# A change to a kernel

A Trainium2 kernel in Tile. Each change is traced through the code before it is run; then its result is given, and at the end why.

## The inputs

From the reference program:

~~~python
D_MODEL = 1024
BATCH = 1
SEQ = 128
DEPTH = 2
DEC_BATCH = 1
DEC_SEQ = 1024
PAST_LEN = 128
GRID_W = 64
N_ATT = (DEPTH + 1) // 2
N_CONV = DEPTH // 2
H_DIFF = 4
DH_DIFF = 64
DIFF_QK = H_DIFF * 2 * DH_DIFF
DIFF_V = H_DIFF * 2 * DH_DIFF
H_MLA = 8
Q_LORA = 256
KV_LORA = 128
QK_NOPE = 64
QK_ROPE = 32
V_MLA = 64
ATT_IN = 2 * DIFF_QK + DIFF_V + Q_LORA + KV_LORA + QK_ROPE
ATT_SPLITS = [DIFF_QK, 2 * DIFF_QK, 2 * DIFF_QK + DIFF_V, 2 * DIFF_QK + DIFF_V + Q_LORA,
              2 * DIFF_QK + DIFF_V + Q_LORA + KV_LORA]
ATT_OUT = DIFF_V + H_MLA * V_MLA
CONV_CH = 512
CONV_WIDTH = 31
POOL_CH = 512
POOL_WINDOWS = (2, 4, 8, 16)
POOL_GROUPS = len(POOL_WINDOWS)
POOL_GC = POOL_CH // POOL_GROUPS
CONV_IN = 2 * CONV_CH + POOL_CH
CONV_OUT = CONV_CH + POOL_CH
D_FF = 4 * D_MODEL
ROPE_BASE = 10000.0
Q_BLOCK = 128
NORM_EPS = 1e-5
DEEPNORM_ALPHA = (2 * DEPTH) ** 0.25
DEEPNORM_BETA = (8 * DEPTH) ** -0.25
kernel_name = 'hybrid_diffattn_mla_conformer_pool_dit'
~~~

The reference program's inputs, by name, type and shape:

~~~text
x_prompt: float32 [1, 128, 1024]
x_sample: float32 [1, 1024, 1024]
cache_diff_k: float32 [1, 1, 128, 4, 128]
cache_diff_v: float32 [1, 1, 128, 4, 128]
cache_mla_ckv: float32 [1, 1, 128, 128]
cache_mla_krope: float32 [1, 1, 128, 32]
c: float32 [1, 1024]
c_ctx: float32 [1024]
w_ada: float32 [2, 1024, 6144]
b_ada: float32 [2, 6144]
ln_mix_g: float32 [2, 1024]
ln_mix_b: float32 [2, 1024]
ln_mlp_g: float32 [2, 1024]
ln_mlp_b: float32 [2, 1024]
w_mlp_in: float32 [2, 1024, 4096]
w_mlp_out: float32 [2, 4096, 1024]
w_att_in: float32 [1, 1024, 1952]
w_uq: float32 [1, 256, 768]
w_ukv: float32 [1, 128, 1024]
q_norm_g: float32 [1, 256]
kv_norm_g: float32 [1, 128]
lam_q1: float32 [1, 64]
lam_k1: float32 [1, 64]
lam_q2: float32 [1, 64]
lam_k2: float32 [1, 64]
diff_norm_g: float32 [1, 128]
w_att_out: float32 [1, 1024, 1024]
w_conv_in: float32 [1, 1024, 1536]
conv_w: float32 [1, 31, 512]
conv_b: float32 [1, 512]
conv_norm_g: float32 [1, 512]
conv_norm_b: float32 [1, 512]
w_pool: float32 [1, 4, 128, 128]
pool_scale: float32 [1, 512]
w_conv_out: float32 [1, 1024, 1024]
~~~

## The kernel

This version passes the check below. Parts that the changes do not touch are left out, as marked.

~~~python
import math
from contextlib import ExitStack, contextmanager
import numpy as np
import concourse.bass as bass
import concourse.tile as tile
from concourse import mybir
from concourse.masks import make_identity
from concourse._compat import with_exitstack
F32 = mybir.dt.float32
F32R = mybir.dt.float32r
AF = mybir.ActivationFunctionType
ALU = mybir.AluOpType
AX = mybir.AxisListType
PSUM = bass.MemoryType.PSUM
P = 128
D = 1024
KD = D // P
# ... lines 18 to 25 left out
HD = 4
HM = 8
NK = 9
CW = 31
PADL = 15
POOLW = (2, 4, 8, 16)
def rope_table():
    def ang(pos, half):
        inv = np.float32(10000.0) ** (-np.arange(half, dtype=np.float32) / np.float32(half))
        return (pos.astype(np.float32)[:, None] * inv.astype(np.float32)[None, :]).astype(np.float32)
    t = np.arange(SEQ_S)
    row, col = t // 64, t % 64
    outs = []
    for half in (16, 8):
        r, c = ang(row, half).astype(np.float64), ang(col, half).astype(np.float64)
        outs.append(np.concatenate([np.cos(r), np.cos(r), np.cos(c), np.cos(c)], 1))
        outs.append(np.concatenate([-np.sin(r), np.sin(r), -np.sin(c), np.sin(c)], 1))
    return np.concatenate(outs, 1).astype(np.float32)
def pool_table():
    out = np.zeros((4, 4, 8), np.float32)
    for g, w in enumerate(POOLW):
        for e, (n, t0) in enumerate(((SEQ_S, 0), (SEQ_S, SEQ_S - 8), (P, 0), (P, P - 8))):
            t = np.arange(t0, t0 + 8)
            lo = np.maximum(t - w // 2, 0)
# ... lines 50 to 56 stand in the diff
    PE, ACT, DVE, POOL, SP = nc.tensor, nc.scalar, nc.vector, nc.gpsimd, nc.sync
    ST = {"a": ACT, "p": POOL, "s": SP}[CFG["st"]]
    LD = {"a": ACT, "p": POOL, "s": SP}[CFG["ld"]]
    dbg = dbg or {}
    def hi(eng, out, src):
        if eng == "a":
            ACT.copy(out, src)
        elif eng == "p":
            POOL.tensor_scalar(out, src, 1.0, 0.0, op0=ALU.mult, op1=ALU.add)
        else:
            DVE.tensor_copy(out, src)
    def lo(eng, out, src, h):
        e = POOL if eng == "p" else DVE
        e.tensor_tensor(out=out, in0=src, in1=h.bitcast(F32), op=ALU.subtract)
    def mm3(ps, l, r, start, stop):
        PE.matmul(ps, l[0], r[0], start=start, stop=False)
        PE.matmul(ps, l[0], r[1], start=False, stop=False)
        PE.matmul(ps, l[1], r[0], start=False, stop=stop)
    def dram(name, shape):
        return tc.dram_tile(shape, F32, name=name)
    class Pipe:
        def __init__(self):
            self.gens = []
        def add(self, g, skip=0):
            if next(g, self) is not self:
                self.gens.append([g, skip])
        def step(self):
            left = []
            for it in self.gens:
                if it[1] > 0:
                    it[1] -= 1
                elif next(it[0], self) is self:
                    continue
# ... lines 90 to 94 left out
    def run_all(g):
        for _ in g:
            pass
    class Order:
# ... lines 99 to 101 left out
        def __init__(self, bufs, rings={}):
            self.free = dict(bufs)
            self.rings = {r: dict(slots=[True] * n, next=0) for r, n in rings.items()}
            self.ops = []
        def slots(self, b):
# ... lines 107 to 109 left out
            return name, r, [(r["next"] + i) % size for i in range(min(n, size))], (r["next"] + n) % size
# ... lines 111 to 120 left out
        def take(self, op):
            for b in op["take"]:
                if b in self.free:
                    self.free[b] -= 1
                else:
                    name, r, op[b if isinstance(b, str) else b[0]], r["next"] = self.slots(b)
# ... lines 127 to 135 left out
        def add(self, eng, ns, fn, deps=(), take=(), give=(), prio=None):
# ... lines 137 to 144 left out
        def emit(self, spare=None):
# ... lines 146 to 150 left out
            while left:
# ... lines 152 to 156 left out
                for e, ops in todo.items():
                    if until[e] > now:
                        later.append(until[e])
                        continue
                    for op in ops[: self.AHEAD]:
                        at = self.ready(op)
                        if at is None:
                            continue
                        if at > now:
                            later.append(at)
                            continue
                        if any(b in short for b in op["take"]) or not self.has(op):
                            short.update(op["take"])
                            continue
# ... lines 171 to 173 left out
                    else:
                        op = spare and spare(e, now)
                        if not op:
                            continue
# ... lines 178 to 184 left out
                assert left == 0 or later and now < 10 ** 6, "no step can go on"
# ... lines 186 to 192 left out
    const = ctx.enter_context(tc.tile_pool(name="const", bufs=1))
    big = ctx.enter_context(tc.tile_pool(name="big", bufs=6))
    rawp = ctx.enter_context(tc.tile_pool(name="rawp", bufs=2))
    def raw_tile(name):
        return rawp.tile([P, 1024], F32, tag="raw", name=name)
    def phase(es, side):
        def mk(nm, b, **k):
            if "space" not in k:
                k["side"] = side
            return es.enter_context(tc.tile_pool(name=nm, bufs=b, reuse_waits="tile", **k))
        return mk
    wcount = [0]
    def load_w(src, pool, mid=None, engs=("a", "v"), name="w"):
        n = wcount[0]
        wcount[0] += 1
        raw = raw_tile(f"raw{n}")
        dst = raw if mid is None else raw.rearrange("p (m n) -> p m n", m=mid)
        SP.dma_start(out=dst, in_=src)
        w = pool.tile([P, 2, 1024], F32R, tag="w", name=f"{name}{n}")
        hi(engs[0], w[:, 0], raw)
        lo(engs[1], w[:, 1], raw, w[:, 0])
        return w
    ident = const.tile([P, P], F32, name="ident")
    make_identity(nc, ident)
# ... lines 217 to 221 left out
    convw = const.tile([P, 4, CW], F32, name="convw")
    cs = const.tile([P, KD, 2], F32, name="cs")
    pick = const.tile([P, 2, 2], F32R, name="pick")
    mods = {}
    for l in range(2):
        for s in (0, 1, 3, 4):
            mods[l, s] = const.tile([P, 2, KD], F32, name=f"mod{l}{s}")
    lam = const.tile([P, 1], F32, name="lam")
    gate_d = {(l, s): dram(f"gate{l}{s}", [2, D]) for l in range(2) for s in (2, 5)}
    xres_d = dram("xres", [NT, P, D])
    COL = {}
    def setup_cond(sp, pst):
        rows = sp.tile([16, P], F32, name="crow")
        for i, name in enumerate(("c", "c_ctx")):
            src = a[name]
            src = src if len(src.shape) == 1 else src.rearrange("x n -> (x n)")
            SP.dma_start(out=rows[8 * i : 8 * i + 8, :], in_=src.rearrange("(r p) -> r p", p=P))
        ps = pst.tile([P, 512], F32, tag="t", name="pscrow")
        PE.transpose(ps[:, :16], rows, ident[:16, :16])
        ACT.activation(cs, ps[:, :16].rearrange("p (c k) -> p k c", c=2), AF.Silu)
        pk = sp.tile([P, 2, 2], F32, name="pk")
        DVE.memset(pk, 0.0)
        for c in range(2):
            DVE.memset(pk[:, c, c : c + 1], 1.0)
# ... lines 246 to 253 stand in the diff
            r = 0
            for name, n in ls:
                src = a[name]
                src = src if len(src.shape) == 1 else src.rearrange("x n -> (x n)")
                SP.dma_start(out=rows[r : r + n, :], in_=src.rearrange("(r p) -> r p", p=P))
                COL[name] = (i, r)
                r += n
                yield
            ps = pst.tile([P, 512], F32, tag="t", name=f"psrow{i}")
            PE.transpose(ps[:, :r], rows[:r, :], ident[:r, :r])
            DVE.tensor_copy(vecs[:, i, :r], ps[:, :r])
        cw = sp.tile([P, 512], F32, name="cw")
        SP.dma_start(out=cw[:CW, :], in_=a["conv_w"][0])
        ps = pst.tile([P, 512], F32, tag="t", name="pscw")
        for i in range(4):
            PE.transpose(ps[:, i * P : i * P + CW], cw[:CW, i * P : (i + 1) * P], ident[:CW, :CW])
        DVE.tensor_copy(convw, ps.rearrange("p (g n) -> p g n", g=4)[:, :, :CW])
        yield
        lq = sp.tile([P, 4, 64], F32, name="lq")
        for j, n in enumerate(("lam_q1", "lam_k1", "lam_q2", "lam_k2")):
            SP.dma_start(out=lq[:, j, :], in_=a[n][0].partition_broadcast(P))
            yield
        lpr = sp.tile([P, 2, 64], F32, name="lpr")
        DVE.tensor_tensor(out=lpr, in0=lq[:, 0::2, :], in1=lq[:, 1::2, :], op=ALU.mult)
        ls = sp.tile([P, 2], F32, name="ls")
        DVE.tensor_reduce(out=ls, in_=lpr, axis=AX.X, op=ALU.add)
        le = sp.tile([P, 2], F32, name="le")
        ACT.activation(le, ls, AF.Exp)
        DVE.tensor_tensor(out=lam, in0=le[:, 0:1], in1=le[:, 1:2], op=ALU.subtract)
        DVE.tensor_scalar(lam, lam, float(LAM_INIT), None, op0=ALU.add)
    def vec(name, k=0, n=1):
        i, r = COL[name]
        return vecs[:, i, r + k : r + k + n]
    gm = {}
    def ada(l, s, h, sp, psm, pst, engs, raws=None, rb=3, ab_=1, between=None):
        c0 = s * D + h * 512
        def raw_half(name):
            return raws.tile([P, 1024], F32, tag="raw", bufs=rb, name=name) if raws else raw_tile(name)
        on_pe = [k for k in range(KD) if engs[2 * k % len(engs)] == "t"]
        off_pe = [k for k in range(KD) if k not in on_pe]
        if on_pe:
            ps = psm[0].tile([P, 512], F32, tag=psm[1], name=f"ada{l}{s}{h}")
        if off_pe:
            acc = sp.tile([P, 2, 512], F32, tag="w", bufs=ab_, name=f"acc{l}{s}{h}")
        for k2 in range(4):
            i = wcount[0]
            wcount[0] += 1
            raw = raw_half(f"raw{i}")
            SP.dma_start(out=raw.rearrange("p (m n) -> p m n", m=2),
                         in_=a["w_ada"][l, k2 * 256 : (k2 + 1) * 256, c0 : c0 + 512].rearrange("(m p) n -> p m n", p=P))
            for _ in range(CFG["bt"]) if between else ():
                next(between, None)
            for m in range(2):
                k = 2 * k2 + m
                rv = raw[:, m * 512 : (m + 1) * 512]
                if k in on_pe:
                    PE.matmul(ps[:2, :], cs[:, k, :], rv, start=k == on_pe[0], stop=k == on_pe[-1] and not off_pe)
                    continue
                for c in range(2):
                    w, e = cs[:, k, c : c + 1], engs[(2 * k + c) % len(engs)]
                    if k == off_pe[0]:
                        (POOL if e == "p" else DVE).tensor_scalar(acc[:, c], rv, w, 0.0, op0=ALU.mult, op1=ALU.add)
                    elif e == "v":
                        DVE.scalar_tensor_tensor(out=acc[:, c], in0=rv, scalar=w, in1=acc[:, c], op0=ALU.mult, op1=ALU.add)
                    else:
                        t = sp.tile([P, 512], F32, tag="am", bufs=ab_, name=f"at{l}{s}{h}{k}{c}")
                        if e == "a":
                            ACT.activation(t, rv, AF.Copy, scale=w)
                        else:
                            POOL.tensor_scalar(t, rv, w, 0.0, op0=ALU.mult, op1=ALU.add)
                        POOL.tensor_tensor(out=acc[:, c], in0=acc[:, c], in1=t, op=ALU.add)
        yield
        if not on_pe:
            ps = psm[0].tile([P, 512], F32, tag=psm[1], name=f"ada{l}{s}{h}")
        for c in range(2) if off_pe else ():
            parts = raw_half(f"ap{l}{s}{h}{c}").rearrange("p (i n) -> p i n", i=2).bitcast(F32R)
            hi("a", parts[:, 0], acc[:, c])
            lo(CFG["qe"][2], parts[:, 1], acc[:, c], parts[:, 0])
            for i in range(2):
                PE.matmul(ps[:2, :], pick[:, c, :], parts[:, i], start=c == 0 and i == 0 and not on_pe, stop=c == 1 and i == 1)
        am = sp.tile([P, 512], F32, tag="am", bufs=ab_, name=f"am{l}{s}{h}")[:2]
        hi(CFG["qe"][3], am, ps[:2, :])
        yield
        pt = pst[0].tile([P, 512], F32, tag=pst[1], name=f"adat{l}{s}{h}")
        for k in range(4):
            PE.transpose(pt[:, k * 2 : k * 2 + 2], am[:, k * P : (k + 1) * P], ident[:2, :2])
        if (l, s) not in mods and (l, s) not in gm:
            gm[l, s] = sp.tile([P, 2, KD], F32, tag="gm", name=f"gm{l}{s}")
        mt = mods.get((l, s), gm.get((l, s)))
        b = vec("b_ada", l * 48 + s * KD + 4 * h, 4).unsqueeze(1).broadcast_to([P, 2, 4])
        DVE.tensor_tensor(out=mt[:, :, 4 * h : 4 * h + 4], in0=pt[:, :8].rearrange("p (k c) -> p c k", k=4), in1=b, op=ALU.add)
        if (l, s) in gate_d and h == 1:
            pg = pst[0].tile([P, 512], F32, tag=pst[1], name=f"gt{l}{s}")
            PE.transpose(pg[:16, :P], mt.rearrange("p c k -> p (c k)"), ident)
# ... lines 348 to 353 stand in the diff
        B = const.tile([P, 2, KD], F32, name=f"B{key}")
        DVE.tensor_scalar(A, mods[l, s_sc], 1.0, None, op0=ALU.add)
        if ln is None:
            B = mods[l, s_sh]
        else:
            g = vec(ln[0], ln[2] * KD, KD).unsqueeze(1).broadcast_to([P, 2, KD])
            b = vec(ln[1], ln[2] * KD, KD).unsqueeze(1).broadcast_to([P, 2, KD])
            DVE.tensor_tensor(out=B, in0=A, in1=b, op=ALU.mult)
            DVE.tensor_tensor(out=B, in0=B, in1=mods[l, s_sh], op=ALU.add)
            DVE.tensor_tensor(out=A, in0=A, in1=g, op=ALU.mult)
        ab[key] = (A, B)
    def make_xm(key, n, src, tmp, pst, engs=("p", "v"), xb=3):
        A, B = ab[key]
        xh = big.tile([P, KD, 384], F32R, tag="big", name=f"xh_{key}{n}")
        xl = big.tile([P, KD, 384], F32R, tag="big", name=f"xl_{key}{n}")
        segs = [(0, 384, 0)] if n < 2 else [(0, 256, 0), (256, 384, 1)]
        for k in range(KD):
            ps = pst.tile([P, 512], F32, tag="t", name=f"xt_{key}{n}{k}")
            for j in range(3):
                PE.transpose(ps[:, j * P : (j + 1) * P], src[3 * n + j][:, k * P : (k + 1) * P], ident)
            t = tmp.tile([P, 384], F32, tag="xt", bufs=xb, name=f"xm_{key}{n}{k}")
            for s0, s1, c in segs:
                ACT.activation(t[:, s0:s1], ps[:, s0:s1], AF.Identity, scale=A[:, c, k : k + 1], bias=B[:, c, k : k + 1])
            hi(engs[0], xh[:, k, :], t)
            lo(engs[1], xl[:, k, :], t, xh[:, k, :])
# ... lines 379 to 383 left out
        st = sp.tile([P, 2, 6], F32, tag="bst", name=f"bst{i}")
# ... lines 385 to 392 left out
    def norm_tile(r, sp, i, on_act=False):
# ... lines 394 to 400 left out
    def load_bc(dst, src_row):
        SP.dma_start(out=dst, in_=src_row.partition_broadcast(P))
# ... lines 403 to 421 left out
    def rope(out, src, tab, nh, d, t, tmp, tag, lo_eng="p"):
# ... lines 423 to 425 left out
        cos = tab[:, t, 0, :].unsqueeze(1).broadcast_to([P, nh, d])
        DVE.tensor_tensor(out=t1, in0=src, in1=cos, op=ALU.mult)
# ... lines 428 to 430 left out
        for f in range(2):
            DVE.tensor_tensor(out=tv[:, :, :, f, :], in0=sv[:, :, :, 1 - f, :],
                              in1=sin[:, :, f, :].unsqueeze(1).broadcast_to([P, nh, 2, h]), op=ALU.mult)
        POOL.tensor_tensor(out=out, in0=t1, in1=t2, op=ALU.add)
    def load_section(wpl, c0, n, raws=None, engs=("a", "v")):
        out = []
        for k2 in range(4):
            i = wcount[0]
            wcount[0] += 1
            raw = raws.tile([P, 1024], F32, tag="raw", bufs=8, name=f"raw{i}") if raws else raw_tile(f"raw{i}")
            rv = raw.rearrange("p (m n) -> p m n", m=2)[:, :, :n]
            SP.dma_start(out=rv, in_=a["w_att_in"][0][k2 * 256 : (k2 + 1) * 256, c0 : c0 + n].rearrange("(m p) n -> p m n", p=P))
            for m in range(2):
                w = wpl.tile([P, 2, 512], F32R, tag="w", name=f"wa{i}{m}")
                hi(engs[0], w[:, 0, :n], rv[:, m])
                lo(engs[1], w[:, 1, :n], rv[:, m], w[:, 0, :n])
                out.append(w)
        return out
    def att_in_phase(x, es, wpl, ws):
        with es:
# ... lines 451 to 455 left out
            late = phase(first, "left")("ai_late", 1)
            psm = pool("ai_psm", 2, space=PSUM)
# ... lines 458 to 464 left out
            SP.dma_start(out=tab64, in_=rt[:, :, 0:128].rearrange("p t (c n) -> p t c n", c=2))
            SP.dma_start(out=tab32, in_=rt[:, :, 128:192].rearrange("p t (c n) -> p t c n", c=2))
            wuq = late.tile([P, 2, 2, 768], F32R, name="wuq")
            for k in range(2):
                raw = tmp.tile([P, 1024], F32, tag="qs", name=f"rawuq{k}")
                SP.dma_start(out=raw[:, :768], in_=a["w_uq"][0, k * P : (k + 1) * P, :])
                hi("a", wuq[:, 0, k, :], raw[:, :768])
                lo("v", wuq[:, 1, k, :], raw[:, :768], wuq[:, 0, k, :])
            wkv = late.tile([P, 2, 2, 512], F32R, name="wkv")
            raw = raw_tile("rawukv")
            SP.dma_start(out=raw, in_=a["w_ukv"][0])
            rv = raw.rearrange("p (h two e) -> p two h e", two=2, e=64)
            for j in range(2):
                hv = wkv[:, 0, j, :].rearrange("p (h e) -> p h e", e=64)
                ACT.copy(hv, rv[:, j])
                DVE.tensor_tensor(out=wkv[:, 1, j, :].rearrange("p (h e) -> p h e", e=64), in0=rv[:, j],
# ... lines 481 to 483 left out
            load_bc(kvg_bc, a["kv_norm_g"][0])
            def tok_cols(t):
                return t * P if t < NS else TOK
            def mla_v(t, slot):
                c0 = {**{i: i * P for i in range(NS)}, "ctx": SEQ_S, "prompt": TOK}[slot]
                ps = psu.tile([P, 512], F32, tag="mm", name=f"mv{slot}")
                mm3(ps, [ckvT[:, i, c0 : c0 + P] for i in range(2)], [wkv[:, i, 1, :] for i in range(2)], True, True)
                if slot == "prompt":
                    vmp = tmp.tile([P, 512], F32, tag="stg", bufs=CFG["stg"], name="vmp")
# ... lines 493 to 505 left out
            SP.dma_start(out=cc, in_=a["cache_mla_ckv"][0, 0])
            ck = tmp.tile([P, 512], F32, tag="stg", bufs=CFG["stg"], name="ck")
            SP.dma_start(out=ck, in_=a["cache_diff_k"][0, 0].rearrange("t h d -> t (h d)"))
            cv = tmp.tile([P, 512], F32, tag="stg", bufs=CFG["stg"], name="cv")
            SP.dma_start(out=cv, in_=a["cache_diff_v"][0, 0].rearrange("t h d -> t (h d)"))
            ps = pst.tile([P, 512], F32, tag="t", name="pscc")
            PE.transpose(ps[:, :P], cc, ident)
            evac2(ps[:, :P], ckvT[:, 0, SEQ_S:TOK], ckvT[:, 1, SEQ_S:TOK])
            ps = pst.tile([P, 512], F32, tag="t", name="psck")
            for h in range(HD):
                PE.transpose(ps[:, h * P : (h + 1) * P], ck[:, h * P : (h + 1) * P], ident)
            kc = tmp.tile([P, 512], F32, tag="stg", bufs=CFG["stg"], name="kc")
# ... lines 518 to 528 left out
            SP.dma_start(out=kp0[:, 64:96], in_=a["cache_mla_krope"][0, 0])
            ps = pst.tile([P, 512], F32, tag="t", name="pskp")
            PE.transpose(ps[:, :P], kp0, ident)
            kp_out(ps[64:, :P], SEQ_S)
            kpp = late.tile([P, P], F32, name="kpp")
            def project(ws, t, n, name):
                ps = (psu if name == "sec_q" and t % 2 else psm).tile([P, 512], F32, tag="mm", name=f"{name}{t}")
                for k in range(KD):
                    mm3(ps[:, :n], xop(x, t, k), [ws[k][:, i, :n] for i in range(2)], k == 0, k == KD - 1)
                return ps
            def sec_a(t, ps):
# ... lines 540 to 551 left out
                if t < NS:
                    kpv = tmp.tile([P, 32], F32, tag="kpv", name=f"kpv{t}")
                    DVE.tensor_copy(kpv, ps[:, 384:416])
                    rope(an[:, 480:512].unsqueeze(1), kpv.unsqueeze(1), tab32, 1, 32, t, tmp, "kp")
# ... lines 556 to 562 left out
                pt = pst.tile([P, 512], F32, tag="t", name=f"sat{t}")
                for j in range(4):
                    PE.transpose(pt[:, j * P : (j + 1) * P], an[:, j * P : (j + 1) * P], ident)
                cq = early.tile([P, 2, 256], F32R, tag="cq", bufs=1, name=f"cq{t}")
                for j in range(2):
                    g = vec("q_norm_g", j)
                    pv = pt[:, j * P : (j + 1) * P]
# ... lines 570 to 574 left out
                g = vec("kv_norm_g")
                ch = ckvT[:, 0, c0 : c0 + P]
                ACT.activation(ch, pt[:, 256:384], AF.Copy, scale=g)
                DVE.scalar_tensor_tensor(out=ckvT[:, 1, c0 : c0 + P], in0=pt[:, 256:384], scalar=g, in1=ch.bitcast(F32),
                                         op0=ALU.mult, op1=ALU.subtract)
                if t < NS:
                    kp_out(pt[64:, 384:512], c0)
                else:
                    DVE.tensor_copy(kpp[64:, :], pt[64:, 384:512])
                yield
                qs = tmp.tile([P, HM, P], F32, tag="qs", name=f"qs{t}")
                for hf in range(2):
                    pq = psu.tile([P, 512], F32, tag="mm", name=f"uq{t}{hf}")
                    for k in range(2):
                        mm3(pq[:, :384], [cq[:, i, k * P : (k + 1) * P] for i in range(2)],
                            [wuq[:, i, k, hf * 384 : (hf + 1) * 384] for i in range(2)], k == 0, k == 1)
                    ACT.activation(qs[:, hf * 4 : hf * 4 + 4, 0:96], pq[:, :384].rearrange("p (h e) -> p h e", h=4), AF.Copy, scale=-(96 ** -0.5))
# ... lines 592 to 597 left out
                for hf in range(2):
                    pq = pst.tile([P, 512], F32, tag="t", name=f"qmt{t}{hf}")
                    for h in range(4):
                        PE.transpose(pq[:, h * P : (h + 1) * P], qs[:, hf * 4 + h, :], ident)
                    if t < NS:
                        st = tmp.tile([P, 4, 2, P], F32R, tag="stgv", name=f"qms{t}{hf}")
                        evac2(pq.rearrange("p (h n) -> p h n", h=4), st[:, :, 0, :], st[:, :, 1, :])
                        for i in range(2):
                            ST.dma_start(out=qm_d[:, hf * 4 : hf * 4 + 4, i, t * P : (t + 1) * P], in_=st[:, :, i, :].bitcast(F32))
                    else:
                        st = tmp.tile([P, 512], F32, tag="stg", bufs=CFG["stg"], name=f"qmp{hf}")
                        ACT.copy(st, pq)
# ... lines 610 to 623 left out
            def tr_out(st, dst, t, nm):
                n = st.shape[1]
                for g in range(n // 4):
                    pt = pst.tile([P, 512], F32, tag="t", name=f"{nm}t{t}{g}")
                    for j in range(4):
                        PE.transpose(pt[:, j * P : (j + 1) * P], st[:, g * 4 + j, :], ident)
                    so = tmp.tile([P, 4, P], F32, tag="stg", bufs=CFG["stg"], name=f"{nm}o{t}{g}")
                    hi("a" if g == 0 or nm == "q" and CFG["qe"][1] == "a" else "v", so, pt.rearrange("p (j n) -> p j n", j=4))
                    ST.dma_start(out=dst[:, g * 4 : g * 4 + 4, t * P : (t + 1) * P], in_=so)
            def split_qk(rop, t, nm):
                st = tmp.tile([P, 8, P], F32, tag="qs", name=f"{nm}s{t}")
                hv = st[:, :, 0:64].bitcast(F32R)
                hi("a", hv, rop)
                POOL.tensor_tensor(out=st[:, :, 64:128], in0=rop, in1=st[:, :, 0:64], op=ALU.subtract)
                return st
            def sec_k(t, ps):
# ... lines 640 to 645 left out
                else:
                    kp = tmp.tile([P, 512], F32, tag="stg", bufs=CFG["stg"], name="kprm")
# ... lines 648 to 651 left out
            def prompt_tr(src, slot):
                pt = pst.tile([P, 512], F32, tag="t", name=f"prt{slot}")
                for j in range(4):
                    PE.transpose(pt[:, j * P : (j + 1) * P], src[:, j * P : (j + 1) * P], ident)
                so = tmp.tile([P, 512], F32, tag="stg", bufs=CFG["stg"], name=f"pro{slot}")
                DVE.tensor_copy(so, pt)
                ST.dma_start(out=pd_d[:, slot, :], in_=so)
            def sec_v(t, ps):
# ... lines 660 to 663 left out
                else:
                    vp = tmp.tile([P, 512], F32, tag="stg", bufs=CFG["stg"], name="vprm")
                    ACT.copy(vp, ps)
                    ST.dma_start(out=o["new_diff_v"][0, 0].rearrange("t h d -> t (h d)"), in_=vp)
                    ST.dma_start(out=pd_d[:, 2, :], in_=vp)
                yield
            def sec_q(t, ps):
                qv = qx.tile([P, 512], F32, tag="qraw", name=f"qraw{t}")
                ACT.activation(qv, ps, AF.Copy, scale=-0.125)
                if t < NS:
                    rq = tmp.tile([P, 8, 64], F32, tag="rop", name=f"rq{t}")
                    rope(rq, qv.rearrange("p (h d) -> p h d", d=64), tab64, 8, 64, t, tmp, "q")
                    st = split_qk(rq, t, "q")
                yield
                if t < NS:
                    pt = pst.tile([P, 512], F32, tag="t", name=f"qrt{t}")
                    for j in range(4):
                        PE.transpose(pt[:, j * P : (j + 1) * P], qv[:, j * P : (j + 1) * P], ident)
                    so = qx.tile([P, 4, P], F32, tag="qro", name=f"qro{t}")
                    hi(CFG["qe"][0], so, pt.rearrange("p (j n) -> p j n", j=4))
# ... lines 684 to 687 left out
            def mla_k(pair):
                cols = slice(pair * P, (pair + 1) * P)
                lw = [wkv[:, i, 0, cols] for i in range(2)]
                for n in range(3):
                    ps = psu.tile([P, 512], F32, tag="mm", name=f"mk{pair}{n}")
# ... lines 693 to 697 left out
                ps = psu.tile([P, 512], F32, tag="mm", name=f"mkp{pair}")
# ... lines 699 to 705 left out
            ws = run(ws, 512, sec_k, (1024, 512), lambda i: mla_k(CFG["mk"].index(i)) if i in CFG["mk"] else None)
            first.close()
            qx = pool("ai_qx", CFG["qx"])
            mid = pool("ai_mid", 1)
            raws = pool("ai_raw", CFG["wa"])
            halves = [(s_, h_) for s_ in (2, 3, 4) for h_ in range(2)]
            def ada_at(i):
                if i in CFG["hp"]:
                    pipe.add(ada(0, *halves.pop(0), mid, (psa, "t"), (psa, "t"), CFG["ae"][1], raws, CFG["wa"], CFG["ab"]), CFG["al"])
# ... lines 715 to 717 left out
            make_ab("f0", 0, 3, 4, ("ln_mix_g", "ln_mix_b", 0))
    def attention_phase():
        ot = [[big.tile([P, KD, 384], F32R, tag="big", name=f"o{part}{n}") for part in range(2)] for n in range(3)]
        with ExitStack() as es:
# ... lines 722 to 725 left out
            vp = pool("at_v", 2)
# ... lines 727 to 731 left out
            def o_parts(k, rows, tok0, n, eh, el, f32src):
                done = 0
                while done < n:
                    c, off = divmod(tok0 + done, 384)
# ... lines 736 to 745 left out
            DVE.tensor_scalar(dg, vec("diff_norm_g"), 1.0 - LAM_INIT, None, op0=ALU.mult)
# ... lines 747 to 789 left out
            class Prompt:
# ... lines 791 to 793 left out
                        self.st = sp.tile([P, 3, 8], F32, tag="pst", bufs=2, name=f"pst{self.nm}")
# ... lines 795 to 814 left out
                def attend_plan(self, od, pr, w, g, rows, give):
                    def tr():
                        self.pt = pst.tile([P, 512], F32, tag="t", name=f"pt{self.nm}{g}")
# ... lines 818 to 832 left out
            class PromptDiff(Prompt):
# ... lines 834 to 844 left out
                def plan(self, od, pr, after):
# ... lines 846 to 852 left out
                    def parts(f):
# ... lines 854 to 885 left out
                return [[ptp.tile([P, 3, 256], F32R, tag="pt", name=f"p{part}{g}{nm}") for g in range(3)] for part in range(2)]
            class Unit:
# ... lines 888 to 916 left out
                def tr(self, g):
                    if self.j == 0:
                        for part in range(2):
                            self.pair.pt[part][g] = ptp.tile([P, 3, 256], F32R, tag="pt", name=f"p{part}{g}{self.nm}")
# ... lines 921 to 1138 left out
    def out_phase(l, ot, w_name, x_first, key, before=None):
        with ExitStack() as es:
# ... lines 1141 to 1150 left out
                pss = [pp.tile([P, 512], F32, tag="mm", name=f"op{l}{t}{h}") for h in range(2)]
# ... lines 1152 to 1156 left out
            if l == 0:
# ... lines 1158 to 1160 left out
                psm = pool("op_psm", 5, space=PSUM)
# ... lines 1162 to 1165 left out
            else:
                wpl = pool("op_w", 4)
                psm = pool("op_psm", 4, space=PSUM)
# ... lines 1169 to 1198 left out
                norm_tile(r, sp, f"o{l}{t}", on_act=CFG["op_act"])
# ... lines 1200 to 1212 left out
    def mlp_phase(l, x, key):
        last = l == 1
        NCH = FF // 256
        with ExitStack() as es:
# ... lines 1217 to 1220 left out
            hp = pool("ml_h", 1)
# ... lines 1222 to 1228 left out
            for i in range(4):
                hp.tile([P, 2, 2, 384], F32R, tag=f"h{3 - i if l else i}", name=f"h{l}_{i}")
# ... lines 1231 to 1242 left out
            def m1(c, n, w):
                ht = hp.tile([P, 2, 2, 384], F32R, tag=f"h{(3 * c + n) % 4}", name=f"h{l}{c}{n}")
                for m in range(2):
                    ps = ps1.tile([P, 512], F32, tag="mm", name=f"m1{l}{c}{n}{m}")
                    for k in range(KD):
                        wt = w[k // 4]
# ... lines 1249 to 1262 left out
                    ps = ps2.tile([P, 512], F32, tag="mm", name=f"m2{l}{c}{t}{h}")
# ... lines 1264 to 1293 left out
            def finish(t, lt):
# ... lines 1295 to 1304 left out
                if last:
                    (POOL if t < CFG["fin_pool"] else DVE).tensor_tensor(out=y[t], in0=y[t], in1=lt[:, 0, :], op=ALU.mult)
# ... lines 1307 to 1311 left out
            for c in range(NCH - 1):
                if adas:
                    pipe.add(ada(*adas.pop(0), adp, (pst, "t"), (pst, "t"), CFG["ae"][2]))
                elif c == RQ and not last:
                    make_ab("a1", 1, 0, 1, ("ln_mlp_g", "ln_mlp_b", 0))
                    make_ab("f1", 1, 3, 4, ("ln_mix_g", "ln_mix_b", 1))
# ... lines 1318 to 1321 left out
                if 0 <= q < 4:
                    assert not adas and not pipe.gens
                    if gs is None:
                        gs = adp.tile([P, D], F32, tag="w", name=f"gs_{l}")
                        load_bc(gs, gate_d[l, 5][0])
                    qs = slice(q * 256, (q + 1) * 256)
                    lh = adp.tile([P, 2, 256], F32, tag="am", name=f"lngb_q{l}{q}")
                    load_bc(lh[:, 0, :], a["ln_mix_g"][l][qs])
                    load_bc(lh[:, 1, :], a["ln_mix_b"][l][qs])
                    POOL.tensor_scalar(lh, lh, ALPHA, 0.0, op0=ALU.mult, op1=ALU.add)
                if end:
                    w2n = load2(c + 1)
                    if last:
                        tl = big.tile([P, 3, D], F32, tag="big", name="tail")
                        lt, gp = tl[:, :2], tl[:, 2]
                        load_bc(lt[:, 0, :], a["ln_mlp_g"][l])
                        load_bc(lt[:, 1, :], a["ln_mlp_b"][l])
# ... lines 1339 to 1342 left out
                for n in range(3):
# ... lines 1344 to 1355 left out
                    for t in CFG["eo"] if end and n == 2 else range(3 * n, 3 * n + 3):
# ... lines 1357 to 1361 left out
                    if end:
                        if n < 2:
                            hts[c + 1, n + 1] = m1(c + 1, n + 1, w1[c + 1])
                        if gp is None:
                            gp = hp.tile([P, 1536], F32, tag=f"h{3 * (c + 1) % 4}", name="gp")[:, :D]
                            load_bc(gp, gate_d[l, 5][1])
                        if not last:
                            x_next.append(make_xm(key, n, y, tmp, pst, engs=CFG["xm_engs"] if n < 2 else CFG["xm_last"]))
# ... lines 1370 to 1372 left out
    def conv_phase(x):
# ... lines 1374 to 1377 left out
        sp = pool("cv_s", 2)
        vp = pool("cv_a", 4)
        zp = pool("cv_z", 4)
        pool = phase(inner, "right")
        if CFG["cvo"]:
            cp = pool("cv_c", 2)
        up = pool("cv_u", 3)
        if not CFG["cvo"]:
            cp = pool("cv_c", 2)
        psm = pool("cv_psm", 4, space=PSUM)
# ... lines 1388 to 1398 left out
        Order.CHAIN = CFG["chain"]
        od = Order({}, {"raw": 2, "w": 4, "mm": 4, "sg": 3, "tap": 3, "cn": 3, "u": 3, "k": 2, "wdg": 2, "l": 2})
        def pieces(n, pad):
            return [(0, 384, pad + n * 384)] if n < 2 else [(0, 256, pad + 768), (256, 128, 2 * pad + SEQ_S)]
        def load(src, mid, lo_eng, pri, name):
            box = {}
            def dma():
                box["raw"] = raw = raw_tile(f"raw{name}")
                SP.dma_start(out=raw.rearrange("p (m n) -> p m n", m=mid), in_=src)
                box["w"] = wp.tile([P, 2, 1024], F32R, tag="w", name=name)
            w = d = box["op"] = od.add("sp", 2500, dma, take=("raw", "w"), prio=pri)
            w = od.add("a", 1050, lambda: hi("a", box["w"][:, 0], box["raw"]), [w], prio=pri)
            w = od.add(lo_eng, 1130 if lo_eng == "v" else 2300, lambda: lo(lo_eng, box["w"][:, 1], box["raw"], box["w"][:, 0]), [w], give=(("raw", d),), prio=pri)
            return box, w
        def proj(box, n, nm, ready, pri, give=()):
            def fn():
                box[nm, n] = ps = psm.tile([P, 512], F32, tag="mm", name=f"cv{nm}{n}")
                w = box["w"]
                for k in range(KD):
                    mm3(ps[:, :384], [w[:, i, k * P : (k + 1) * P] for i in range(2)], [x[n][i][:, k, :] for i in range(2)], k == 0, k == KD - 1)
            return od.add("pe", 3850, fn, ready + late[n], take=("mm",), give=give, prio=pri)
        late = [[], [], [od.add("x", CFG["late"], lambda: None)]]
        us, cv, acps, dgs, zs, gated, wrs, win, done, tabs = {}, {}, {}, {}, {}, {}, {}, {}, {}, {}
        last = [None] * 3
        def conv_in(i, pri):
            (bg, rg), (ba, ra) = [load(W[:, c * P : (c + 1) * P].rearrange("(k p) n -> p k n", p=P), KD, CFG["clo"][2 * i + e], pri, f"wc{c}")
# ... lines 1425 to 1431 left out
            for n in range(3):
# ... lines 1433 to 1441 left out
                s = od.add("a", 500, sig, [g], take=("sg",), give=(("mm", g),), prio=pri)
                gated[i, n] = od.add("v", 480, mul, [s, q, st], give=(("mm", q), ("sg", s)), prio=pri)
        never = dict(end=None, eng=None)
        class Taps:
            def __init__(self, i, c0, c1):
                self.i, self.c0, self.c1, self.m = i, c0, c1, c1 - c0
                self.need = gated[i, min((c1 + PADL - 1) // 384, 2)]
                self.at, self.v, self.ends = CFG["npe"][i], None, []
# ... lines 1450 to 1456 left out
            def acc(self, c0, c1):
                if self.i not in cv:
                    cv[self.i] = vp.tile([P, UN], F32, tag="acc", name=f"acc{self.i}")
                return cv[self.i][:, c0:c1]
            def step(self, now, last):
# ... lines 1462 to 1470 left out
                def fn():
                    src, w = self.tap(j, self.c0, self.c1)
                    acc = self.acc(self.c0, self.c1)
                    if begins:
                        DVE.tensor_scalar(acc, src, w, 0.0 if CFG["npe"][self.i] else vec("conv_b", self.i), op0=ALU.mult, op1=ALU.add)
                    else:
                        DVE.scalar_tensor_tensor(out=acc, in0=src, scalar=w, in1=acc, op0=ALU.mult, op1=ALU.add)
# ... lines 1478 to 1489 left out
        def pe_taps(i):
            npe = CFG["npe"][i]
            for n, (c0, c1) in enumerate(PCH[i] if npe else ()):
                box = {}
                def fn(c0=c0, c1=c1, box=box, n=n):
                    box["ps"] = psk.tile([P, 512], F32, tag="k", name=f"tp{i}{n}")[:, : c1 - c0]
                    for j in range(npe):
                        PE.matmul(box["ps"], dgs[i][:, j, :], us[i][:, j + c0 : j + c1], start=j == 0, stop=j == npe - 1)
                p = od.add("pe", npe * (c1 - c0) * 168 // 100, fn, [gated[i, min((c1 + PADL - 1) // 384, 2)], diags[i]], take=("k",), give=(("wdg", diags[i]),) if n == 2 else (), prio=CFG["ppri"][i])
                over = [u for u in units if u.i == i and u.c0 < c1 and c0 < u.c1]
                def merge(c0=c0, c1=c1, box=box):
                    acc = cv[i][:, c0:c1]
                    DVE.scalar_tensor_tensor(out=acc, in0=box["ps"], scalar=vec("conv_b", i), in1=acc, op0=ALU.add, op1=ALU.add)
# ... lines 1503 to 1506 left out
        def diag(i):
            npe = CFG["npe"][i]
            def fn():
                dgs[i] = sp.tile([P, max(CFG["npe"]), P], F32, tag="wdg", bufs=2, name=f"wdg{i}")
                for j in range(npe):
                    ACT.activation(dgs[i][:, j, :], ident, AF.Copy, scale=convw[:, i, j : j + 1])
            if npe:
                diags[i] = od.add("a", 280 * npe, fn, [us[i, "op"]], take=("wdg",), prio=500 + i)
        def spare(e, now):
            if e == "v":
                live = [u for u in units if u.at < CW][: CFG["live"]]
                for force in (False, True):
                    for u in live:
# ... lines 1520 to 1522 left out
        def pool_in(gs, pri):
            zin = {g: [] for g in gs}
            ws = {g: load(W[:, (8 + g) * P : (9 + g) * P].rearrange("(k p) n -> p k n", p=P), KD, CFG["clo"][8 + g], pri, f"wz{g}") for g in gs}
# ... lines 1526 to 1532 left out
            for n in range(3):
                for g in gs:
# ... lines 1535 to 1539 left out
                    zin[g].append(od.add("a", 500, out, [q, st[g]], give=(("mm", q),), prio=pri))
            for g in gs:
                windows(g, zin[g], pri + CFG["wpri"])
        def windows(g, ready, pri):
            w, box = POOLW[g], {}
            e = CFG["we"][g]
# ... lines 1546 to 1565 left out
        def parts(n):
            if n not in oc:
                oc[n] = [big.tile([P, KD, 384], F32R, tag="big", name=f"oc{part}{n}") for part in range(2)]
            return oc[n]
        def pool_out(g, n, pri):
            box = {}
            sc = vec("pool_scale", g)
            def fn():
                m = 384 if n < 2 else ZN - 768
                box["ps"] = psl.tile([P, 512], F32, tag="t", name=f"wp{g}{n}")
                PE.matmul(box["ps"][:, :m], wrs[g], zs[g][:, HB + n * 384 : HB + n * 384 + m], start=True, stop=True)
            def out(part):
                for c0, d0, q in [(0, 0, 384)] if n < 2 else [(0, 0, 256), (256 + HB, 256, 128)]:
                    oh, ol = [t[:, 4 + g, d0 : d0 + q] for t in parts(n)]
# ... lines 1580 to 1587 left out
        def norm(n, pri):
            xn, ready = {}, []
            need = [op for i in range(4) for op in done[i, n]] + [done.get(n - 1)]
            for j in range(3):
                t = 3 * n + j
                b = {}
                def tr(t=t, b=b):
                    c0 = t * P if t < NS else SEQ_S + PADL
                    b["ps"] = ps = psk.tile([P, 512], F32, tag="k", name=f"ct{t}")
                    for i in range(4):
                        PE.transpose(ps[:, i * P : (i + 1) * P], cv[i][:, c0 : c0 + P], ident)
# ... lines 1599 to 1617 left out
            for i in range(4):
                b = {}
                def back(i=i, b=b):
                    b["ps"] = ps = psl.tile([P, 512], F32, tag="t", name=f"cb{n}{i}")
                    for j in range(3):
                        PE.transpose(ps[:, j * P : (j + 1) * P], xn[j][:, i * P : (i + 1) * P], ident)
                def silu(i=i, b=b):
                    b["t"] = sp.tile([P, 384], F32, tag="sg", bufs=3, name=f"cs{n}{i}")
                    ACT.activation(b["t"], b["ps"][:, :384], AF.Silu, scale=vec("conv_norm_g", i), bias=vec("conv_norm_b", i))
                p = done[n] = od.add("pe", 340, back, ready, take=("l",), give=[("cn", r) for r in ready] if i == 3 else (), prio=pri)
                s = od.add("a", 560, silu, [p], take=("sg",), give=(("l", p),), prio=pri)
                oh = CFG["ohi"]
                w = od.add(oh, 560, lambda i=i, b=b: hi(oh, parts(n)[0][:, i, :], b["t"]), [s, last[n]], prio=pri)
                od.add("v", 470, lambda i=i, b=b: lo("v", parts(n)[1][:, i, :], b["t"], parts(n)[0][:, i, :]), [w], give=(("sg", s),), prio=pri)
        def small():
            tabs["pcnt"] = sp.tile([P, 4, 4, HB], F32, tag="pcnt", bufs=1, name="pcnt")
            load_bc(tabs["pcnt"], a["pcnt"])
            for g in range(4):
                wrs[g] = sp.tile([P, P], F32, tag="wpr", bufs=4, name=f"wpr{g}")
                SP.dma_start(out=wrs[g], in_=a["w_pool"][0, g])
        tabs["op"] = od.add("sp", 2000, small, prio=250)
        for n, w in enumerate(CFG["cord"]):
# ... lines 1640 to 1644 left out
        units += [Taps(i, PCH[i][a_][0], PCH[i][b_][1]) for i, a_, b_ in CFG["tseq"]]
        for i in range(4):
            pe_taps(i)
        for n in range(3):
            norm(n, CFG["npri"])
            for g in (int(c) for w in CFG["cord"] if isinstance(w, str) for c in w):
                pool_out(g, n, CFG["npri"])
        wo = {}
        for k in (4, 5, 6, 7):
            box, _ = load(a["w_conv_out"][0, k * P : (k + 1) * P, :], 1, CFG["wolo"], CFG["wopri"], f"wo1{k}")
            wo[k] = box
        with tc.manual_schedule(engines={getattr(mybir.EngineType, e) for e in CFG["cman"]}):
            od.emit(spare)
        inner.close()
        return [oc[n] for n in range(3)], ({k: b["w"] for k, b in wo.items()}, psl, outer, mid.close)
    es_in = ExitStack()
    wpl = phase(es_in, "left")("ai_w", CFG["wp"])
    with ExitStack() as es:
        pool = phase(es, "right")
        xp = pool("s0x", CFG["xb"])
        tmp = pool("s0t", 2)
        psm = pool("s0_psm", 2, space=PSUM)
        pst = pool("s0_pst", 3, space=PSUM)
        with tc.manual_schedule(engines={mybir.EngineType.SP}):
            with ExitStack() as es2:
                pool = phase(es2, "right")
                sp = pool("s0", 1)
                ap_ = pool("s0a", 1)
# ... lines 1673 to 1682 stand in the diff
                    for t in range(3 * n, 3 * n + 3):
# ... lines 1684 to 1689 stand in the diff
            x[0] = make_xm("a0", 0, xs, tmp, pst, xb=2)
            load_x(1)
            x[1] = make_xm("a0", 1, xs, tmp, pst, xb=2)
    att_in_phase(x, es_in, wpl, ws)
    ot = attention_phase()
    wp = ctx.enter_context(tc.tile_pool(name="wp", bufs=4, side="right", reuse_waits="tile"))
    with tc.manual_schedule(engines={mybir.EngineType.SP}):
        x = out_phase(0, ot, "w_att_out", True, "f0")
    x = mlp_phase(0, x, "a1")
    oc, before = conv_phase(x)
    with ExitStack() as es:
        if CFG["spo"]:
            es.enter_context(tc.manual_schedule(engines={mybir.EngineType.SP}))
        x = out_phase(1, oc, "w_conv_out", False, "f1", before)
    mlp_phase(1, x, None)
_INS = ['x_prompt', 'x_sample', 'cache_diff_k', 'cache_diff_v', 'cache_mla_ckv', 'cache_mla_krope', 'c', 'c_ctx',
        'w_ada', 'b_ada', 'ln_mix_g', 'ln_mix_b', 'ln_mlp_g', 'ln_mlp_b', 'w_mlp_in', 'w_mlp_out',
        'w_att_in', 'w_uq', 'w_ukv', 'q_norm_g', 'kv_norm_g', 'lam_q1', 'lam_k1', 'lam_q2', 'lam_k2', 'diff_norm_g', 'w_att_out',
        'w_conv_in', 'conv_w', 'conv_b', 'conv_norm_g', 'conv_norm_b', 'w_pool', 'pool_scale', 'w_conv_out']
_OUTS = [('y_prompt', (1, 128, 1024)), ('y_sample', (1, 1024, 1024)), ('new_diff_k', (1, 1, 128, 4, 128)),
         ('new_diff_v', (1, 1, 128, 4, 128)), ('new_mla_ckv', (1, 1, 128, 128)), ('new_mla_krope', (1, 1, 128, 32))]
def kernel(**inputs):
    import numpy as _np
    import concourse.bacc as _bacc
    import concourse.tile as _tile
    from concourse import mybir as _mybir
# ... lines 1716 to 1731 left out
~~~

## The check

Each version is built for the chip and then run in the instruction-level simulator with its race detector on. The run must end, and the outputs must be finite and agree with the reference within bounds. A version can fail by a data race, a semaphore race, a deadlock, NaN or inf, wrong values, a read of memory that it has not written, or a refusal by the build. The simulator fills memory that was never written with NaN and refuses most reads of bytes that still belong to an earlier tile. Tile gives a tile its slot at its first write; tiles of one tag take their slots in the order in which the code first writes them, while other ready work may be reordered; a deadlock over slots is found when the kernel is built.

## Change 1, to the kernel above

~~~diff
--- before.py
+++ after.py
@@ -50,7 +50,7 @@
             hi = np.minimum(t + w // 2 - 1, n - 1)
             out[g, e] = w / (hi - lo + 1).astype(np.float32)
     return out
-CFG = {'fin_v': (6, 7), 'eo': (8, 6, 7), 'xm_last': ('p', 'v'), 'cvo': 0, 'spo': 0, 'wt': 0, 'wopri': 2000, 'wolo': 'v', 'mk': (2, 3, 4, 5), 'al': 1, 'ab': 2, 'hp': (0, 2, 5, 7, 10, 12), 'oa': (2, 5), 'bt': 2, 'xb': 6, 'qe': 'aapa', 'wp': 10, 'sa': ('p', 'v'), 'ae': ('vvvvtttttttttttt', 'v', 'vp', 'va'), 'pn': (46, 62), 'dpri': {'AV': 279, 'TF': -71, 'T': 79, 'CB': 324, 'O': -91, 'RC': 21, 'EX': 285, 'MX': 29, 'LO': 71, 'HI': 12, 'S': -214, 'N': -247, 'NO': 34}, 'dlp': (0, 1, 2), 'mpri': {'AV': 298, 'TF': -153, 'T': -2, 'CB': 63, 'O': 155, 'RC': -35, 'EX': 194, 'MX': 108, 'LO': 298, 'HI': -84, 'S': -403, 'N': 48, 'NO': -214}, 'mlp': (), 'qx': 2, 'a0': 1, 'stg': 3, 'wa': 4, 'st': 'a', 'ld': 's', 'sp_prio': 0, 'm1_prio': (0, 0, 0), 'rq': (10, 10), 'wo': 'vvvvvvvv', 'op_act': True, 'op_xm': ('a', 'v'), 'fin_pool': 9, 'xm_engs': ('p', 'v'), 'lo': 'ppp', 'nd': (21, 21, 20, 16), 'npe': (8, 8, 8, 8), 'cord': (0, 1, 2, 3, '3', '2', '10'), 'tpri': 1000, 'npri': 0, 'wpri': 0, 'cpri': 0, 'we': 'pppp', 'oxb': 2, 'tseq': ((0, 0, 0), (0, 1, 2), (1, 0, 2), (2, 0, 2), (3, 0, 0), (3, 1, 1), (3, 2, 2)), 'live': 4, 'pq': 2, 'sth': 6, 'chain': 60, 'ohi': 'a', 'ppri': (110, 210, 310, 410), 'late': 25000, 'clo': 'vvvvvvvvvvvv', 'cman': ('Activation', 'DVE', 'Pool'), 'tch': (((0, 369), (369, 1167)), ((0, 1167),), ((0, 1167),), ((0, 384), (384, 768), (768, 1167)))}
+CFG = {'fin_v': (6, 7), 'eo': (8, 6, 7), 'xm_last': ('p', 'v'), 'cvo': 0, 'spo': 0, 'wt': 0, 'wopri': 2000, 'wolo': 'v', 'mk': (2, 3, 4, 5), 'al': 1, 'ab': 2, 'hp': (0, 2, 5, 7, 10, 12), 'oa': (2, 5), 'ao': (0, 1, 2), 'bt': 2, 'xb': 6, 'qe': 'aapa', 'wp': 10, 'sa': ('p', 'v'), 'ae': ('vvvvtttttttttttt', 'v', 'vp', 'va'), 'pn': (46, 62), 'dpri': {'AV': 279, 'TF': -71, 'T': 79, 'CB': 324, 'O': -91, 'RC': 21, 'EX': 285, 'MX': 29, 'LO': 71, 'HI': 12, 'S': -214, 'N': -247, 'NO': 34}, 'dlp': (0, 1, 2), 'mpri': {'AV': 298, 'TF': -153, 'T': -2, 'CB': 63, 'O': 155, 'RC': -35, 'EX': 194, 'MX': 108, 'LO': 298, 'HI': -84, 'S': -403, 'N': 48, 'NO': -214}, 'mlp': (), 'qx': 2, 'a0': 1, 'stg': 3, 'wa': 4, 'st': 'a', 'ld': 's', 'sp_prio': 0, 'm1_prio': (0, 0, 0), 'rq': (10, 10), 'wo': 'vvvvvvvv', 'op_act': True, 'op_xm': ('a', 'v'), 'fin_pool': 9, 'xm_engs': ('p', 'v'), 'lo': 'ppp', 'nd': (21, 21, 20, 16), 'npe': (8, 8, 8, 8), 'cord': (0, 1, 2, 3, '3', '2', '10'), 'tpri': 1000, 'npri': 0, 'wpri': 0, 'cpri': 0, 'we': 'pppp', 'oxb': 2, 'tseq': ((0, 0, 0), (0, 1, 2), (1, 0, 2), (2, 0, 2), (3, 0, 0), (3, 1, 1), (3, 2, 2)), 'live': 4, 'pq': 2, 'sth': 6, 'chain': 60, 'ohi': 'a', 'ppri': (110, 210, 310, 410), 'late': 25000, 'clo': 'vvvvvvvvvvvv', 'cman': ('Activation', 'DVE', 'Pool'), 'tch': (((0, 369), (369, 1167)), ((0, 1167),), ((0, 1167),), ((0, 384), (384, 768), (768, 1167)))}
 @with_exitstack
 def trunk(ctx: ExitStack, tc: tile.TileContext, a: dict, o: dict, dbg=None):
     nc = tc.nc
@@ -246,8 +246,8 @@
         DVE.tensor_copy(pick, pk)
     def setup(sp, pst):
         lists = [
-            [("b_ada", 96), ("conv_b", 4), ("conv_norm_g", 4), ("conv_norm_b", 4), ("pool_scale", 4)],
-            [("ln_mix_g", 16), ("ln_mix_b", 16), ("ln_mlp_g", 16), ("ln_mlp_b", 16), ("q_norm_g", 2), ("kv_norm_g", 1), ("diff_norm_g", 1)],
+            [("b_ada", 96)],
+            [("conv_b", 4), ("conv_norm_g", 4), ("conv_norm_b", 4), ("pool_scale", 4), ("ln_mix_g", 16), ("ln_mix_b", 16), ("ln_mlp_g", 16), ("ln_mlp_b", 16), ("q_norm_g", 2), ("kv_norm_g", 1), ("diff_norm_g", 1)],
         ]
         for i, ls in enumerate(lists):
             rows = sp.tile([P, P], F32, name=f"rows{i}")
@@ -348,6 +348,42 @@
             gs = sp.tile([16, P], F32, tag="gs", name=f"gs{l}{s}")
             DVE.tensor_copy(gs, pg[:16, :P])
             ST.dma_start(out=gate_d[l, s].rearrange("c (k p) -> (c k) p", p=P), in_=gs)
+    def ada_rows(l, s, sp, psm, pst, off, raws, between):
+        ps = [psm[0].tile([P, 512], F32, tag=psm[1], name=f"ada{l}{s}{h}") for h in range(2)]
+        acc = [sp.tile([P, 2, 512], F32, tag="w", bufs=2, name=f"acc{l}{s}{h}") for h in range(2)]
+        on = [k for k in range(KD) if k not in off]
+        for k in range(KD):
+            i = wcount[0]
+            wcount[0] += 1
+            raw = raws.tile([P, 1024], F32, tag="raw", bufs=8, name=f"raw{i}")
+            SP.dma_start(out=raw, in_=a["w_ada"][l, k * P : (k + 1) * P, s * D : (s + 1) * D])
+            if k % 4 == 3:
+                next(between, None)
+            for h in range(2):
+                rv = raw[:, h * 512 : (h + 1) * 512]
+                if k in on:
+                    PE.matmul(ps[h][:2, :], cs[:, k, :], rv, start=k == on[0], stop=False)
+                    continue
+                for c in range(2):
+                    w = cs[:, k, c : c + 1]
+                    if k == off[0]:
+                        DVE.tensor_scalar(acc[h][:, c], rv, w, 0.0, op0=ALU.mult, op1=ALU.add)
+                    else:
+                        DVE.scalar_tensor_tensor(out=acc[h][:, c], in0=rv, scalar=w, in1=acc[h][:, c], op0=ALU.mult, op1=ALU.add)
+        for h in range(2):
+            for c in range(2):
+                parts = raws.tile([P, 2, 512], F32, tag="raw", bufs=8, name=f"ap{l}{s}{h}{c}").bitcast(F32R)
+                hi("a", parts[:, 0], acc[h][:, c])
+                lo("v", parts[:, 1], acc[h][:, c], parts[:, 0])
+                for i in range(2):
+                    PE.matmul(ps[h][:2, :], pick[:, c, :], parts[:, i], start=False, stop=c == 1 and i == 1)
+            am = sp.tile([P, 512], F32, tag="am", bufs=2, name=f"am{l}{s}{h}")[:2]
+            hi("a", am, ps[h][:2, :])
+            pt = pst[0].tile([P, 512], F32, tag=pst[1], name=f"adat{l}{s}{h}")
+            for k in range(4):
+                PE.transpose(pt[:, k * 2 : k * 2 + 2], am[:, k * P : (k + 1) * P], ident[:2, :2])
+            b = vec("b_ada", l * 48 + s * KD + 4 * h, 4).unsqueeze(1).broadcast_to([P, 2, 4])
+            DVE.tensor_tensor(out=mods[l, s][:, :, 4 * h : 4 * h + 4], in0=pt[:, :8].rearrange("p (k c) -> p c k", k=4), in1=b, op=ALU.add)
     ab = {}
     def make_ab(key, l, s_sh, s_sc, ln):
         A = const.tile([P, 2, KD], F32, name=f"A{key}")
@@ -1673,10 +1709,9 @@
                 raws = pool("s0w", 8)
                 setup_cond(sp, pst)
                 small = setup(sp, pst)
+                next(small)
                 for s_ in range(2):
-                    for h_ in range(2):
-                        run_all(ada(0, s_, h_, ap_, (psm, "mm"), (pst, "t"), CFG["ae"][0], raws, 8, between=small))
-                run_all(small)
+                    ada_rows(0, s_, ap_, (psm, "mm"), (pst, "t"), CFG["ao"], raws, small if s_ else iter(()))
                 make_ab("a0", 0, 0, 1, None)
                 xs, x = {}, [None] * 3
                 def load_x(n):
@@ -1684,6 +1719,7 @@
                         xs[t] = xp.tile([P, D], F32, tag="x", name=f"x0_{t}")
                         SP.dma_start(out=xs[t], in_=x_in(t))
                 load_x(2)
+                run_all(small)
                 x[2] = make_xm("a0", 2, xs, tmp, pst, xb=2)
                 ws = load_section(wpl, 1536, 416, raws, CFG["sa"])
                 load_x(0)
~~~

### Trace

1. Hunks in order.
 - `CFG`: adds `'ao': (0, 1, 2)`.
 - `setup`: `lists[0]` shrinks to `b_ada` alone (96 rows). The four conv/pool names move to the head of `lists[1]`, so the `COL` entries change.
 - `ada_rows` is new. It uses PSUM tags `psm[1]` (two tiles) and `pst[1]` (one per half), SBUF tags "w" (bufs 2), "am" (bufs 2) and "raw" (bufs 8), plus `cs`, `pick`, `ident`, `vecs` and `mods`.
 - Start phase: the four `run_all(ada(...))` calls and the `run_all(small)` after them go. In come one `next(small)` and two `ada_rows` calls. The first gets `iter(())` as `between`, the second gets `small`.
 - `run_all(small)` now stands after `load_x(2)`.

2. Row packing. `lists[0]` gives r = 96. `lists[1]` gives 4+4+4+4 = 16, then 16·4 = 64 more to 80, then 2+1+1 to 84. Both fit `rows`, which has 128 partitions. The old counts were 112 and 68. The declared width of `vecs` is left out, but 96 is below the 112 that the earlier version already wrote into one slice.

3. `wcount`, raw loads and SBUF slots. Row block k loads `a["w_ada"][l, k*P:(k+1)*P, s*D:(s+1)*D]`, [128, 1024], into a [128, 1024] tile, so the shapes agree. For s = 0, k = 0..7 fill the 8 "raw" slots. Four `parts` tiles ([P, 2, 512] F32, the same 4096 bytes per partition) then reuse slots that have come free.
 - Could the ring jam? Slot 0 is free once k = 0's DVE operations have read it, and these depend only on `cs` and the DMA. The matmuls for k = 3..7 read slots 3..7 and `cs`, and besides these need only the two PSUM tiles. For s = 1, raw 0 waits at most for a free slot, which the reads of the s = 0 tiles release. No consumer waits on a later producer here.

4. PSUM and accumulation. `psm` has 2 buffers and `ada_rows` takes two "mm" tiles, one bank each ([P, 512] F32 is 2 KiB). `on` = [3, 4, 5, 6, 7], so k = 3 has `start=True`. The `parts` matmuls use `start=False`, with `stop` at c = 1, i = 1. Each half owns its bank, so neither half's start clears the other's has_written bits; the Trainium skill's PSUM page gives the cleared region as the 2 KiB bank times the written quadrants.
 For s = 1 the two tiles reuse the banks after `hi("a", am, ps[h][:2, :])` has read them, and the start at k = 3 resets them.

5. `acc`: k = 0 equals `off[0]`, so `tensor_scalar` writes `acc[h][:, c]` for both c and both h before k = 1 and k = 2 add to it. All halves are written before `hi("a", parts[:, 0], acc[h][:, c])` reads them. `pick[:, c, :]` is F32R against F32R `parts`, the same pairing as in `ada`. `lo("v", ...)` takes the subtraction on DVE with SBUF operands. These are legal.

6. The bias read. Question: who writes `vecs[:, 0, ...]` before the first `vec("b_ada", ...)`? The generator `setup` must be run by hand.
 - First `next(small)`: i = 0, `rows0` is allocated, r = 0. The inner loop takes `("b_ada", 96)`, issues the DMA into `rows[0:96]`, sets `COL["b_ada"] = (0, 0)` and r = 96, and reaches the `yield` that stands inside that inner loop. It stops there.
 - The lines after the inner loop, `PE.transpose(ps[:, :r], rows[:r, :], ident[:r, :r])` and `DVE.tensor_copy(vecs[:, i, :r], ps[:, :r])`, have not run. They come only at the second `next`.

7. Next, `ada_rows(0, 0, ..., iter(()))`. At k = 3 and k = 7, `next(between, None)` draws on an empty iterator, so `small` does not move. Does anything else advance it? `setup_cond` is a plain call made before, and nothing inside `ada_rows` names `small`.
 At the end of h = 0 comes `b = vec("b_ada", 0*48 + 0*KD + 0, 4)`. `COL["b_ada"]` exists, so there is no KeyError, and `b` is `vecs[:, 0, 0:4]`. `DVE.tensor_tensor(out=mods[0, 0][:, :, 0:4], in0=pt..., in1=b, op=ALU.add)` is emitted now. h = 1 does the same with `vecs[:, 0, 4:8]`.
 The copy into `vecs[:, 0, :96]` is emitted only in the second call, at s = 1, k = 3.

8. Could Tile put the copy first all the same? Dependencies are taken in the order in which the code issues accesses. The read comes before the write, so the copy becomes a write after a read and is ordered behind the add. No edge makes the add wait for it, so the read meets bytes that no printed line has written.

9. Compare the old flow. `ada` with `bt` = 2 advanced `small` twice for each of four k2 loads, 8 times in the first half. Five names in list 0 give five yields, and the sixth `next` passed the transpose and the copy. The bias read came after that. In the new flow one name gives one yield, and one `next` is one short.
 The second call is sound: at s = 1, k = 3, `next` runs the transpose and the copy, then loads `conv_b` and yields. The b_ada read for s = 1 (columns 8..15) follows it.

10. Could an unseen line fill `vecs`? Its allocation lies in left-out lines 217 to 221. No printed line writes it except the `tensor_copy` in `setup`.

11. Moved `run_all(small)`: `make_ab("a0", 0, 0, 1, None)` has `ln` None and reads only `mods`, so it needs no list 1 column. The first printed reader after that in this phase is `make_xm`, which uses `ab`. `load_x(2)` puts three loads into `xp` with `xb` = 6 buffers, and its SP queue position before the small loads blocks nothing printed. The conv, lambda and list 1 data finish before `att_in_phase`.

12. Space: "w" grows from one to two 4 KiB buffers and "am" from one to two 2 KiB buffers, 6 KiB per partition in `ap_`. The total cannot be formed from the printed lines.

13. Weighing. The fault in steps 6 to 8 is certain on every schedule: the first `ada_rows` adds a bias from `vecs[:, 0, 0:8]` before anything has been written there, and on this first use the tile has no write at all. The forecast is a read of memory never written. If the read were let through, it would carry NaN into `mods[0, 0]`, hence into `make_ab("a0")`, but the read itself comes first.

Verdict before the run: it reads memory that it has not written, or goes out of bounds (chance of passing: 3 in 100).

### Result

The version read memory that it had not written, or went out of bounds.

~~~text
RuntimeError: Attempt to read data for sbuf tensor vecs_73 (id: 9) accessed memory that's uninitialized
~~~

## Trying a fix

Steps 6 to 8 found this fault: the unwritten tensor `vecs_73` is `vecs`, read through `b` at columns 0 to 3 by the first `ada_rows`. The repair must emit the list 0 transpose and copy before that read; a second `next(small)` does so.

~~~diff
--- before.py
+++ after.py
@@ -1711,4 +1711,5 @@
                 small = setup(sp, pst)
                 next(small)
+                next(small)
                 for s_ in range(2):
                     ada_rows(0, s_, ap_, (psm, "mm"), (pst, "t"), CFG["ao"], raws, small if s_ else iter(()))
~~~

The second `next` emits the transpose and the copy of all 96 columns, then loads `conv_b` and yields, so both `ada_rows` calls read written columns. The two later `next` calls and `run_all(small)` finish list 1 before its first printed reader. The number of tiles is unchanged. The earlier `rows1` load needs no later work. The remaining risk is a fault in `ada_rows` that the read hid. Chance of passing: 90 in 100.

The patched version passed the check.

The run confirms that a second `next(small)` closes the uninitialized read and that no hidden fault shows in the check; the patched version was not run on a chip. It cures the fault by putting the write before its reader. It gives up a little of the intended order: the `conv_b` load now goes out on SP before the first `w_ada` load. No other printed place needs mending.

## Why change 1 failed

The rule comes from the code's order of emission: a generator's work after its last inner `yield` exists only once the next `next` is made, and Tile orders a read only behind writes already emitted. Before the change, the advances inside `ada` made that call in time. A chip would be harmed too (not run): the add would put whatever bytes lie there into `mods[0, 0]`, the shift of "a0".

The trace in hindsight. Step 6 decided the case by running the generator by hand to its first `yield`; steps 7 and 8 hold, adding that nothing else moves `small` and that the later copy cannot go ahead of the read. Recounted: 96 and 84 rows against the old 112 and 68; eight advances in the old first half, the copy on the sixth; 6 KiB more in `ap_`.

Step 10 rested on left-out lines for the allocation of `vecs`; the message settles that the bytes read were unwritten. Step 12 left the space total open; the program reached the simulator, and the patched version keeps those buffers and passes.

To carry over. When a change regroups the work between a generator's yields or changes how often it is advanced, count the `next` calls by hand and check that the write after the last `yield` of a group is emitted before its first reader.
